# A change to a kernel

A Trainium2 kernel in raw Bass. Each change is traced through the code before it is run; then its result is given, and at the end why.

## The inputs

From the reference program:

~~~python
D_MODEL = 1024
BATCH = 1
SEQ = 128
DEPTH = 2
DEC_BATCH = 1
DEC_SEQ = 512
PAST_LEN = 128
GRID_W = 64
D_SSM = 1024
HEAD_DIM_SSM = 64
N_HEADS_SSM = D_SSM // HEAD_DIM_SSM
N_GROUPS_SSM = 4
D_STATE = 128
D_CONV = 5
SSD_CHUNK = 128
CONV_DIM = D_SSM + 2 * N_GROUPS_SSM * D_STATE
D_GMLP = 1024
N_GROUPS_GMLP = 8
GMLP_GROUP_DIM = D_GMLP // N_GROUPS_GMLP
GMLP_CHUNK = 128
IN_SIZES = (CONV_DIM, D_SSM, 2 * N_HEADS_SSM, D_GMLP, D_GMLP, D_GMLP, D_MODEL, D_MODEL)
D_IN = CONV_DIM + D_SSM + 2 * N_HEADS_SSM + 3 * D_GMLP + 2 * D_MODEL
EPS = 1e-6
kernel_name = 'hybrid_ssd_gmlp_diffusion_step'
_drawn_inputs = setup_inputs
def setup_inputs(seed: int = 0) -> dict:
    key = jax.random.key(seed)
    ks = jax.random.split(key, 24)
    nrm = jax.random.normal
    f32 = jnp.float32
    dt_lo = CONV_DIM + D_SSM
    dt_hi = dt_lo + 2 * N_HEADS_SSM
    w_in = nrm(ks[5], (DEPTH, D_MODEL, D_IN), f32) * D_MODEL ** -0.5
    w_in = w_in.at[:, :, dt_lo:dt_hi].multiply(0.1)
    dt_init = jnp.exp(jax.random.uniform(ks[8], (DEPTH, 2, N_HEADS_SSM), f32,
                                         np.log(1e-3), np.log(1e-1)))
    dt_bias = dt_init + jnp.log(-jnp.expm1(-dt_init))
    return {
        'x_prompt': nrm(ks[0], (BATCH, SEQ, D_MODEL), f32),
        'x_sample': nrm(ks[1], (DEC_BATCH, DEC_SEQ, D_MODEL), f32),
        'state_ssm': 0.5 * nrm(ks[2], (DEC_BATCH, DEPTH, 2, N_HEADS_SSM, HEAD_DIM_SSM, D_STATE), f32),
        'c': nrm(ks[3], (DEC_BATCH, D_MODEL), f32),
        'c_ctx': nrm(ks[4], (D_MODEL,), f32),
        'w_ada': nrm(ks[6], (DEPTH, D_MODEL, 3 * D_MODEL), f32) * 0.5 * D_MODEL ** -0.5,
        'b_ada': 0.01 * nrm(ks[7], (DEPTH, 3 * D_MODEL), f32),
        'norm_w': 1.0 + 0.1 * nrm(ks[9], (DEPTH, D_MODEL), f32),
        'w_in': w_in,
        'conv_w': nrm(ks[10], (DEPTH, D_CONV, CONV_DIM), f32) * D_CONV ** -0.5,
        'conv_b': 0.01 * nrm(ks[11], (DEPTH, CONV_DIM), f32),
        'dt_bias': dt_bias,
        'a_log': jnp.log(jax.random.uniform(ks[12], (DEPTH, 2, N_HEADS_SSM), f32, 1.0, 16.0)),
        'd_skip': 1.0 + 0.1 * nrm(ks[13], (DEPTH, N_HEADS_SSM), f32),
        'ssm_norm_w': 1.0 + 0.1 * nrm(ks[14], (DEPTH, D_SSM), f32),
        'w_out_m': nrm(ks[15], (DEPTH, D_SSM, D_MODEL), f32) * D_SSM ** -0.5,
        'sgu_ln_w': 1.0 + 0.1 * nrm(ks[16], (DEPTH, D_GMLP), f32),
        'sgu_ln_b': 0.1 * nrm(ks[17], (DEPTH, D_GMLP), f32),
        'w_sp': nrm(ks[18], (DEPTH, N_GROUPS_GMLP, GMLP_CHUNK, GMLP_CHUNK), f32) * GMLP_CHUNK ** -0.5,
        'b_sp': 1.0 + 0.1 * nrm(ks[19], (DEPTH, N_GROUPS_GMLP, GMLP_CHUNK), f32),
        'w_out_g': nrm(ks[20], (DEPTH, D_GMLP, D_MODEL), f32) * D_GMLP ** -0.5,
        'w_out': nrm(ks[21], (DEPTH, D_MODEL, D_MODEL), f32) * D_MODEL ** -0.5,
        'final_norm_w': 1.0 + 0.1 * nrm(ks[22], (D_MODEL,), f32),
    }
def setup_inputs(seed=0):
    import zlib
    import numpy as np
    out = dict(_drawn_inputs(seed))
    spreads = {}
    factors = {'conv_b': 2.886,
     'd_skip': 12.576,
     'sgu_ln_w': 5.518,
     'sgu_ln_b': 4.897,
     'b_sp': 5.325,
     'ssm_norm_w': 2.768}
    for name, (base, spread) in spreads.items():
        noise = np.random.default_rng([zlib.crc32(name.encode()), seed]).standard_normal(out[name].shape)
        drawn = base * np.exp(spread * noise) if base else spread * noise
        out[name] = __import__('jax').numpy.asarray(drawn.astype(out[name].dtype))
    for name, factor in factors.items():
        out[name] = (out[name] * factor).astype(out[name].dtype)
    return out
~~~

## The kernel

This version passes the check below. Parts that the changes do not touch are left out, as marked.

~~~python
from contextlib import ExitStack
import concourse.bass as bass
from concourse import mybir
P = 128
DEPTH, DM = 2, 1024
KC = DM // P
CTX, LAT = 128, 512
TOK = CTX + LAT
HALF = TOK // 2
GW, GH = 64, LAT // 64
NCH = TOK // P
NH, HD, NG = 16, 64, 4
HPG = NH // NG
GC = HPG * HD
TAPS = 5
PAD = TAPS // 2
CW = CTX + PAD + LAT
LAT0 = CTX + PAD
RAW = CW + 2 * PAD
PITCH = (RAW + 7) // 8 * 8
NCONV = 16
EPS = 1e-6
N_TILES = 1 + NCONV + 8 + 16 + 8 + 32 + 8
DT_AT = 1
LAST = ((0, 2), (2, 5))
V_AT = (2, 5, 8, 11, 14, 17, 20, 24)
CONV_AT = tuple(p for p in range(25) if p != DT_AT and p not in V_AT)
T_UZ, T_G, T_ZM, T_M, T_OUT = 25, 41, 57, 65, 81
RAWT, NRAW = 4, 2
DTG = 4
WQ = 4
def weight_at(p):
    if p == DT_AT:
        return 0
    if p in CONV_AT:
        return 1 + CONV_AT.index(p)
    if p in V_AT:
        return 17 + V_AT.index(p)
    if p >= T_OUT or p < T_G:
        return p
    if p >= T_M:
        return 51 + 4 * ((p - T_M) // 2) + (p - T_M) % 2
    if p >= T_ZM:
        return 41 + p - T_ZM
    return 49 + 4 * ((p - T_G) // 2) + (p - T_G) % 2
F32 = mybir.dt.float32
F32R = mybir.dt.float32r
ALU = mybir.AluOpType
ACT = mybir.ActivationFunctionType
AXX = mybir.AxisListType.X
A_UNITS = [(c, g) for g in range(NG) for c in range(NCH)]
B_UNITS = [(c, g) for c in range(NCH) for g in range(NG)]
NU = len(A_UNITS)
A_AT = [(19 + a, 2) for a in range(7)] + [(26 + a // 3, 2 + 3 * (a % 3)) for a in range(14)]
X_AT = [(p + 2, 8 if p + 1 in V_AT else 5) for p in CONV_AT[8:]]
VT_AT = [(p + 1, 6 if p < RAWT else 3) for p in V_AT]
PBB_AT = (27, 8)
SP_AT = [(30, 4), (31, 4), (32, 4), (34, 4), (36, 4), (38, 4), (39, 6), (40, 6)]
B_AT = [divmod(8 * T_G + 6 * b, 8) for b in range(NU + 2)]
B_AT = [(T_G - 2, 4), (T_G - 1, 8)] + [(p, k + 1) for p, k in B_AT[2:]]
STANDS = sorted([(at, "a", n) for n, at in enumerate(A_AT)] + [(at, "x", n) for n, at in enumerate(X_AT)]
                + [(at, "v", n) for n, at in enumerate(VT_AT)] + [(PBB_AT, "pbb", 0)]
                + [(at, "sp", n) for n, at in enumerate(SP_AT)] + [(at, "b", n) for n, at in enumerate(B_AT)])
TPS = [(what, n) for at, what, n in STANDS if what in ("x", "v")]
def stands(p):
    return [(at[1], what, n) for at, what, n in STANDS if at[0] == p]
def tp_no(what, n):
    return TPS.index((what, n)) + 1
JOBS_FIRST = [(0, q, h) for h in (0, 1) for q in (1, 0)]
NF = len(JOBS_FIRST)
JOBS_LATER = [(0, 2, 0), (0, 2, 1)] + [(1, q, h) for q in (1, 0, 2) for h in (0, 1)]
ADA_AT = [[T_ZM + n + 4 for n in range(5)] + [T_M + n + 1 for n in range(15)] + [T_OUT + n + 1 for n in range(4)],
          [T_M + n + 1 for n in range(8)]]
ADA_BASE = (0, 24)
JOB_AT = [{T_M: 1, T_M + 4: 2, T_M + 8: 3, T_M + 12: 4, T_OUT + 1: 5, T_OUT + 5: 6}, {T_M + 6: 7, T_M + 10: 8}]
def ada_step(L, p):
    return ADA_BASE[L] + ADA_AT[L].index(p + 1) if p + 1 in ADA_AT[L] else None
def order_act():
    out = [(8 * (T_UZ + n + 1), "uz", n) for n in range(16)] + [(8 * (T_G + 2 * j + 1), "glg", j) for j in range(8)]
    out += [(8 * p + k + 0.5, what, n) for (p, k), what, n in STANDS if p > T_UZ and what in ("a", "b")]
    out += [(8 * 28 + 4, "root", 0)] + [(8 * p + k + 5, "yghi", j) for j, (p, k) in enumerate(SP_AT)]
    return [(what, n) for at, what, n in sorted(out)]
def order_dve():
    out = [(8 * (T_UZ + n + 1) + 1, "uz", n) for n in range(1, 16, 2)]
    out += [(8 * (T_G + 2 * j + 2) + 1, "og", j) for j in range(8)]
    out += [(8 * p + k, "a", n) for n, (p, k) in enumerate(A_AT) if 9 <= n < NU]
    out += [(8 * 26 + 3 + 3 * c, "bn", c) for c in range(NCH)] + [(8 * 27 + 7.5, "var", 0), (8 * 28 + 5, "rv", 0),
                                                                             (8 * 28 + 1.5, "pbb", 0)]
    out += [(8 * 28 + 6 + 3 * c, "ln", c) for c in range(NCH)] + [(8 * (31 + i) + 1.5, "scan", i) for i in range(6)]
    for j, (p, k) in enumerate(SP_AT):
        out += [(8 * p + k + 4, "sp", j), (8 * p + k + 7, "yglo", j)]
    out += [(8 * p + k, "b", n) for n, (p, k) in enumerate(B_AT)]
    return [(what, n) for at, what, n in sorted(out)]
class Chain:
    def __init__(self, eng, sem):
        self.eng, self.sem, self.n = eng, sem, 0
    def mark(self, ins):
        ins.then_inc(self.sem, 1)
        self.n += 1
        return self.n
    def wait(self, n=None):
        self.eng.wait_ge(self.sem, self.n if n is None else n)
    def link(self, ins):
        self.mark(ins)
        self.wait()
def build(nc, xT, wts, wada, cT, bada, normw, finalw, ssmw, convw, dtb, alog, dskip, lnw, lnb,
          wsp, bsp, h0, yT, st_out, x_mid, cum_dram):
    ctx = ExitStack()
    mga_dram = nc.dram_tensor("mga_dram", (P, KC, TOK), F32, kind="Internal").ap()
    xf_dram = nc.dram_tensor("xf_dram", (P, KC, TOK), F32, kind="Internal").ap()
    ex_dram = nc.dram_tensor("ex_dram", (DEPTH, NG, 2, HPG, TOK), F32, kind="Internal").ap()
    pos = [1152]
    def region(nbytes):
        at = pos[0]
        pos[0] += (nbytes + 31) // 32 * 32
        assert pos[0] <= nc.sbuf_usable_end, pos[0]
        return at
    def place(name, shape, at, dt=F32):
        return nc.alloc_sbuf_tensor_at(name, shape, dt, offset=at)
    def new(name, shape, dt=F32):
        n = 4
        for s in shape[1:]:
            n *= s
        return place(name, shape, region(n), dt)
    ACTB = KC * TOK * 4
# ... lines 126 to 129 left out
    w_st = new("w_st", [P, 2, KC * P])
    w_hi = new("w_hi", [P, 2, KC * P], F32R)
# ... lines 132 to 140 left out
    uz = place("uz", [P, KC, TOK], r_uz)
# ... lines 142 to 219 left out
    acc = [ctx.enter_context(nc.psum_tensor(f"acc{i}", [P, 2, 512], F32)) for i in range(2)]
    X = [ctx.enter_context(nc.psum_tensor(f"X{i}", [P, 512], F32)) for i in range(4)]
    def sem(name):
        return ctx.enter_context(nc.semaphore(name))
    w_landed = [sem("w_landed0"), sem("w_landed1")]
    w_split, tile_done, w_go = sem("w_split"), sem("tile_done"), sem("w_go")
# ... lines 226 to 233 left out
    row_mm, row_out, job_read = sem("row_mm"), sem("row_out"), sem("job_read")
# ... lines 235 to 260 left out
    sel_ready, vraw_ready, dtw_ready = sem("sel_ready"), sem("vraw_ready"), sem("dtw_ready")
# ... lines 262 to 266 left out
    s_act, s_dve, s_pool = sem("s_act"), sem("s_dve"), sem("s_pool")
    def ada_first(n):
        return ada_pre[:, n, :, :] if n < 4 * NF - 1 else ada_st[:, 0, :, :]
    def job_rows(n):
        return acc[n][:, 0, :] if n < 2 else X[2][:, :]
    def acc_of(t):
        return acc[t % 2]
    def f(ap):
        return ap.bitcast(F32)
    def chunk_off(c):
        return 0 if c == 0 else LAT0 + P * (c - 1)
    def xcols(pair, c):
        return pair[1][:, 0:P] if c == 0 else pair[0][:, P * (c - 1):P * c]
    def sq_base(n):
        return 7 * n - max(n - 1, 0) // 2
    def evacuated(eng, t):
        eng.wait_ge(acc_free[t % 2], t // 2 + 1)
    def halves(buf):
        return buf[:, 0:TOK].rearrange("p (b n) -> p b n", b=2)
    block = ctx.enter_context(nc.Block())
    @block.sync
    def _(sp):
        def weight(t, slot):
            src = wts[t // N_TILES * N_TILES + weight_at(t % N_TILES), :, :]
            sp.dma_start(w_st[:, slot, :], src).then_inc(w_landed[slot], 16)
        def ada(n):
            if n >= 2:
                sp.wait_ge(ada_used, n - 1)
            L, q, hf = JOBS_LATER[n // 4]
            sp.dma_start(ada_st[:, n % 2, :, :], wada[L, q, hf, n % 4, :, :, :]).then_inc(ada_in[n % 2], 16)
        def load_consts():
            for dst, src in ((convw_sb, convw), (dtb_sb, dtb), (ea, alog), (finalw_sb, finalw), (ssmw_sb, ssmw),
                             (dskip_sb, dskip), (lnw_sb, lnw)):
                dst = dst[0:32] if dst is dtb_sb else dst[:]
                sp.dma_start(dst, src).then_inc(consts_in, 16)
        sp.dma_start(c_sb[:, :, :], cT).then_inc(c_in, 16)
        sp.dma_start(xr[:, 0:KC // 2, :], xT[:, 0:KC // 2, :]).then_inc(x_half, 16)
        sp.dma_start(xr[:, KC // 2:KC, :], xT[:, KC // 2:KC, :]).then_inc(x_in, 16)
        sp.dma_start(bada_sb[:, :, :], bada).then_inc(norm_in, 16)
        sp.dma_start(normw_sb[:, :, :], normw).then_inc(norm_in, 16)
        for n in range(4 * NF):
            L, q, hf = JOBS_FIRST[n // 4]
            sp.dma_start(ada_first(n), wada[L, q, hf, n % 4, :, :, :]).then_inc(pre_in[n // 2], 16)
            if n in (7, 11):
                weight(n // 11, n // 11)
        load_consts()
        for t in range(2, DEPTH * N_TILES):
            L, p = divmod(t, N_TILES)
            sp.wait_ge(w_split, WQ * (t - 1))
            weight(t, t % 2)
            j = (p - T_G - 5) // 2
            if 0 <= j < KC and p == T_G + 2 * j + 5:
                evacuated(sp, L * N_TILES + T_G + 2 * j + 1)
                sp.dma_start(mga_dram[:, j, :], c_buf[(1, 4)[j % 2]][:, :]).then_inc(mga_out[j % 2], 16)
            if p == T_ZM + 1:
                sp.wait_ge(tile_done, L * N_TILES + T_ZM)
                for half in xf_stored:
                    sp.wait_ge(half, 32 * KC // 2 * (L + 1))
                for i, k in enumerate((slice(0, KC // 2), slice(KC // 2, KC))):
                    sp.dma_start(xf[:, k, :], xf_dram[:, k, :]).then_inc(xf_in[i], 16)
            if p == T_ZM + 5:
                sp.wait_ge(tile_done, L * N_TILES + T_ZM)
                for half in mga_out:
                    sp.wait_ge(half, 16 * KC // 2 * (L + 1))
                sp.dma_start(mga[:, :, :], mga_dram).then_inc(mga_in, 16)
            for i in range(len(ADA_AT[L])):
                if p == (ADA_AT[L][i - 2] + 3 if i >= 2 else T_ZM + 3):
                    if i == 0:
                        sp.wait_ge(y_out, NU * (L + 1))
                    ada(ADA_BASE[L] + i)
        for k in range(KC):
            sp.wait_ge(fin_ready, k + 1)
            sp.dma_start(yT[:, k, :], xr[:, k, :]).then_inc(out_done, 16)
        sp.wait_ge(out_done, 16 * KC)
        sp.wait_ge(st_stored, 32 * NG * DEPTH)
        sp.wait_ge(x_stored, 16)
    @block.gpsimd
    def _(pool):
        own = Chain(pool, s_pool)
        nc.gpsimd.memset(tri[:, :, :], 1.0)
        nc.gpsimd.memset(maskb[:, :], 1.0)
        nc.gpsimd.memset(ident[:, :], 0.0)
        nc.gpsimd.memset(ones[:, :], 1.0)
        own.link(nc.gpsimd.memset(eps_sb[:, :], EPS))
        for d in range(2):
            nc.gpsimd.affine_select(out=tri[:, d, :], in_=tri[:, d, :], compare_op=ALU.is_ge, fill=0.0,
                                    base=-d, pattern=[[1, P]], channel_multiplier=-1)
        nc.gpsimd.affine_select(out=maskb[:, :], in_=maskb[:, :], compare_op=ALU.is_ge, fill=0.0,
                                base=0, pattern=[[-1, P]], channel_multiplier=1)
        nc.gpsimd.affine_select(out=ident[:, :], in_=ident[:, :], compare_op=ALU.not_equal, fill=1.0,
                                base=0, pattern=[[-1, P]], channel_multiplier=1).then_inc(consts_made, 1)
        def quarter(slot, q):
            return slice(KC * P // WQ * q, KC * P // WQ * (q + 1))
        def split(slot, landed, done):
            pool.wait_ge(w_landed[slot], landed)
            if done is not None:
                pool.wait_ge(tile_done, done)
                pool.sem_inc(w_go, 1)
        def split_hi(slot, q):
            cols = quarter(slot, q)
            nc.gpsimd.tensor_copy(w_hi[:, slot, cols], w_st[:, slot, cols]).then_inc(s_pool, 1)
        def split_lo(slot, q, n):
            cols = quarter(slot, q)
            pool.wait_ge(s_pool, n)
            nc.gpsimd.tensor_tensor(w_lo[:, slot, cols], w_st[:, slot, cols], f(w_hi[:, slot, cols]),
                                    ALU.subtract).then_inc(w_split, 1)
        base = own.n
        for slot in range(2):
            split(slot, 16, None)
            split_hi(slot, 0)
            for q in range(WQ):
                if q + 1 < WQ:
                    split_hi(slot, q + 1)
                split_lo(slot, q, base + WQ * slot + q + 1)
        with pool.Fori(1, DEPTH * N_TILES // 2) as i:
            for slot in range(2):
                split(slot, 16 * i + 16, 2 * i + slot - 1)
                split_hi(slot, 0)
                for q in range(WQ):
                    if q + 1 < WQ:
                        split_hi(slot, q + 1)
                    split_lo(slot, q, 2 * WQ * i + (base + WQ * slot + q + 1))
    @block.tensor
    def _(pe):
        mm = nc.tensor.matmul
        def tile(t, hi, lo, ready=None, hooks=(), more=0):
            if t >= 2:
                pe.wait_ge(acc_free[t % 2], t // 2)
            for k in range(KC):
                last = chunk(t, k, hi, lo, ready, more)
                if k == KC - 1:
                    last.then_inc(tile_done, 1)
                for at, hook in hooks:
                    if at == k + 1:
                        hook()
        def split_in(t, k):
            if k * WQ % KC == 0:
                pe.wait_ge(w_split, WQ * t + k * WQ // KC + 1)
        def chunk(t, k, hi, lo, ready=None, more=0):
            a, s, cols = acc_of(t), t % 2, slice(k * P, (k + 1) * P)
            split_in(t, k)
            for n, (w, x) in enumerate(((w_hi, hi), (w_lo, hi), (w_hi, lo))):
                if ready is not None and n != 1:
                    pe.wait_ge(ready[n // 2], 8 * ready[2] + k + 1)
                for hf in range(2):
                    n1 = HALF + hf * more
                    last = mm(a[:, hf, 0:n1], w[:, s, cols], x[:, k, hf * HALF:hf * HALF + n1],
                              start=(k == 0 and n == 0), stop=(k == KC - 1 and n == 2))
            return last
        def dt_chunk(t, k, hi, lo, more=0):
            a, s = acc_of(t), t % 2
            for x in (hi, lo):
                for hf in range(2):
                    n1 = HALF + hf * more
                    last = mm(a[0:64, hf, 0:n1], w_hi[:, s, k * P:k * P + 64], x[:, k, hf * HALF:hf * HALF + n1],
                              start=(k == 0 and x is hi), stop=(k == KC - 1 and x is lo))
            return last
        def dt_tile(t, hi, lo, more=0):
            pe.wait_ge(dtw_ready, t // N_TILES + 1)
            if t >= 2:
                pe.wait_ge(acc_free[t % 2], t // 2)
            for k in range(KC):
                last = dt_chunk(t, k, hi, lo, more)
            last.then_inc(tile_done, 1)
        def opening(hi, lo):
            ready = (hhi_ready, h_ready, 0)
            for k in range(KC // 2):
                chunk(0, k, hi, lo, ready)
                if k == 1:
                    first_mm(2)
            first_tp(2)
            pe.wait_ge(dtw_ready, 1)
            for k in range(KC // 2):
                dt_chunk(1, k, hi, lo)
                if k == 1:
                    first_mm(3)
            first_tp(3)
            for k in range(KC // 2, KC):
                last = chunk(0, k, hi, lo, ready)
            last.then_inc(tile_done, 1)
            for k in range(KC // 2, KC):
                last = dt_chunk(1, k, hi, lo)
            last.then_inc(tile_done, 1)
        def job_mm(n):
            pe.wait_ge(ada_used, 4 * n)
            pe.wait_ge(job_read, NF + n - 1)
            for v in range(2):
                for j in range(4):
                    last = nc.tensor.transpose(X[2 + v][:, P * j:P * (j + 1)], ada_acc[n % 2][:, v, P * j:P * (j + 1)],
                                               ident[:, :])
            last.then_inc(ada_mm, 1)
        def keep_pace(n):
            for _ in range(n):
                mm(acc[0][:, 1, 0:2 * P], ident[:, :], tri[:, :, :].rearrange("p d n -> p (d n)"), start=True, stop=True)
        def first_mm(n):
            pe.wait_ge(sc_ready, 1)
            at = 4 * n
            if n == 2:
                pe.wait_ge(job_read, 1)
            if n == 3:
                pe.wait_ge(row_out, 3)
            for k in range(KC):
                j = k % DTG
                if n == 0 and k == DTG:
                    keep_pace(2)
                if j == 0:
                    pe.wait_ge(pre_in[(at + k // 2) // 2], 32)
                last = mm(job_rows(n)[32 * j:32 * j + 32, :], scp[:, k, :], ada_first(at + k // 2)[:, k % 2, :],
                          start=(k < DTG), stop=(k >= DTG))
            last.then_inc(row_mm, 1)
        def first_tp(n):
            pe.wait_ge(row_out, n + 1)
            if n > 1:
                pe.wait_ge(job_read, n)
            for j in range(4):
                last = mm(X[min(2 + n, 3)][:, 0:8].rearrange("p (v j) -> p j v", v=2)[:, j, :],
                          ada_row[:, n % 2, P * j:P * (j + 1)], sel[:, 0:2], start=True, stop=True)
            last.then_inc(ada_mm, 1)
        def stat_mm(n):
            pe.wait_ge(ssq_ready, n + 1)
            for c in range(NCH):
                last = mm(X[0][:, c:c + 1], ssq[:, P * c:P * (c + 1)], ones[:, 0:1], start=True, stop=True)
            last.then_inc(stat_ready, 1)
        def stat_part(n):
            pe.wait_ge(ssq_ready, n + 1)
            for c in range(NCH):
                last = mm(X[0][:, c:c + 1], ssq[:, P * c:P * (c + 1)], ones[:, 0:1], start=True, stop=True)
            last.then_inc(part_ready, 1)
        def stat_last(n):
            pe.wait_ge(part_out, n // 2)
            pe.wait_ge(sq_ready, 8 * n + KC)
            for c in range(NCH):
                last = mm(X[0][:, 8 + c:9 + c], c_buf[3][:, P * c:P * (c + 1)], ones[:, 0:1], start=True, stop=True)
            last.then_inc(stat_ready, 1)
        def last_tile(t, hi, lo):
            pe.wait_ge(acc_free[t % 2], t // 2)
            a, s = acc_of(t), t % 2
            for part, (c0, c1) in enumerate(LAST):
                rows = slice(P * c0, P * c1)
                for k in range(KC):
                    if part == 0:
                        split_in(t, k)
                    cols = slice(k * P, (k + 1) * P)
                    for n, (w, x) in enumerate(((w_hi, hi), (w_lo, hi), (w_hi, lo))):
                        last = mm(a[:, part, 0:P * (c1 - c0)], w[:, s, cols], x[:, k, rows],
                                  start=(k == 0 and n == 0), stop=(k == KC - 1 and n == 2))
# ... lines 513 to 521 left out
        def last_sums(part):
            pe.wait_ge(part_out, DEPTH)
            pe.wait_ge(sq_ready, 8 * 2 * DEPTH + KC + part)
            for c in range(*LAST[part]):
                last = mm(X[0][:, 8 + c:9 + c], c_buf[3][:, P * c:P * (c + 1)], ones[:, 0:1], start=True, stop=True)
            last.then_inc(stat_ready, 1)
        def last_bc(part):
            pe.wait_ge(rstd_ready, 2 * DEPTH + 1 + part)
            c0, c1 = LAST[part]
            for c in range(c0, c1):
                last = nc.tensor.transpose(X[1 + part][:, P * (c - c0):P * (c - c0 + 1)],
                                           rst[:, 1, c:c + 1].broadcast_to([P, P]), ident[:, :])
            last.then_inc(rbc_ready, 1)
        def stat_bc(n):
            pe.wait_ge(rstd_ready, n + 1)
            for c in range(NCH):
                last = nc.tensor.transpose(xcols((X[0], X[1]), c), rst[:, 1, c:c + 1].broadcast_to([P, P]), ident[:, :])
            last.then_inc(rbc_ready, 1)
        def transposes(src, n):
            if n > 1:
                pe.wait_ge(tp_out, n - 1)
            for c in range(NCH):
                last = nc.tensor.transpose(xcols((X[0], X[1]), c), src(c), ident[:, :])
            last.then_inc(tp_ready, 1)
        def dt_transposes(L):
            pe.wait_ge(dtrow_ready, L + 1)
            for c in range(NCH):
                last = mm(X[2][:, 32 * c:32 * (c + 1)], c_buf[0][0:64, P * c:P * (c + 1)], sel[0:64, :],
                          start=True, stop=True)
            last.then_inc(tmT_ready, 1)
            if L == 0:
                pe.wait_ge(diag_ready, 1)
                mm(X[3][:, 0:32 * DEPTH], ones[0:32, :], ea_diag[:, :, :].rearrange("p l h -> p (l h)"),
                   start=True, stop=True).then_inc(ea_mm, 1)
# ... lines 556 to 586 left out
        def b_burst(L, b):
            base = NU * L
            if b >= 2:
                u = b - 2
                c, g = B_UNITS[u]
                s = u % 2
                pe.wait_ge(m_ready, base + u + 1)
                if u > 0:
                    pe.wait_ge(y_out, base + u)
                if u == HPG:
                    pe.wait_ge(scan_done, L + 1)
# ... lines 598 to 613 left out
            if b < NU:
# ... lines 615 to 618 left out
                else:
                    pe.wait_ge(gm_ready, base + b)
                mm(X[2][:, 0:P], bc[:, g, off:off + P], bc[:, 4 + g, off:off + P],
                   start=True, stop=True).then_inc(fbg_ready, 1)
        def pbb_products(L):
            pe.wait_ge(wsp_in, 48 * (L + 1))
            pe.wait_ge(tp_out, 16 * (L + 1))
            for i in range(2):
                last = mm(X[i][:, :], ones[:, :], wsp_sb[:, 4 * i:4 * i + 4, :].rearrange("p g n -> p (g n)"),
                          start=True, stop=True)
            last.then_inc(pbb_mm, 1)
        def spatial(L, g):
            if g == 0:
                pe.wait_ge(ln_ready, NCH * (L + 1))
                pe.wait_ge(pbb_ready, L + 1)
            else:
                pe.wait_ge(sp_used, 8 * L + g)
            for c in range(NCH):
                last = mm(xcols((X[0], X[1]), c), v_tok[:, g, c, :], wsp_sb[:, g, :],
                          start=True, stop=True)
            last.then_inc(sp_mm, 1)
        pe.wait_ge(consts_made, 1)
        pe.wait_ge(sel_ready, 1)
        keep_pace(12)
        first_mm(0)
        stat_mm(0)
        first_tp(0)
        stat_bc(0)
        first_mm(1)
        keep_pace(3)
        first_tp(1)
        keep_pace(2)
        for L in range(DEPTH):
            T0 = L * N_TILES
            h = (h_hi, h_lo)
            def x_transposes(j):
                pe.wait_ge(conv_done, NCONV * L + 9 + j)
                transposes(lambda c: xo[:, j % 2, chunk_off(c):chunk_off(c) + P], 16 * L + tp_no("x", j))
            def v_transposes(j):
                if L > 0 and V_AT[j] < RAWT:
                    pe.wait_ge(hpre_ready, 8 * (L + 1))
                    pe.wait_ge(vraw_ready, L)
                else:
                    evacuated(pe, T0 + V_AT[j])
                transposes(lambda c: c_buf[j % 2][:, P * c:P * (c + 1)], 16 * L + tp_no("v", j))
            def stand(what, n):
                return lambda: {"a": lambda: a_burst(L, n), "x": lambda: x_transposes(n),
                                "v": lambda: v_transposes(n), "pbb": lambda: pbb_products(L),
                                "sp": lambda: spatial(L, n), "b": lambda: b_burst(L, n)}[what]()
            def within(p):
                return [(k, stand(what, n)) for k, what, n in stands(p)]
            if L == 0:
                opening(*h)
            else:
                pe.wait_ge(sh_ready, 2 * L)
                tile(T0, p_hi, p_lo, ready=(phi_ready, plo_ready, L - 1), more=2,
                     hooks=[(4, lambda: stat_last(2 * L)), (6, lambda: stat_bc(2 * L))])
            for p in range(1 if L > 0 else DT_AT + 1, T_G):
                hooks = within(p)
                if p == DT_AT + 1:
                    hooks = [(6, lambda: dt_transposes(L))]
                raw_rows = L > 0 and p < RAWT
                rows, more = ((p_hi, p_lo), 2) if raw_rows else (h, 0)
                if p == DT_AT:
# ... lines 683 to 713 left out
    def _(act):
        own = Chain(act, s_act)
        A = nc.scalar.activation
        def free(t, ins):
            ins.then_inc(acc_free[t % 2], 1)
        def pieces(a, dst_ctx, dst_lat, L, parts=P):
            n0 = (HALF - CTX) // GW
            if L % 2 == 0:
                lat = dst_lat.rearrange("p (r w) -> p r w", w=GW)
            else:
                lat = dst_lat.rearrange("p (w r) -> p r w", r=GH)
            return [(dst_ctx, a[0:parts, 0, 0:CTX]),
                    (lat[:, 0:n0, :], a[0:parts, 0, CTX:HALF].rearrange("p (r w) -> p r w", w=GW)),
                    (lat[:, n0:GH, :], a[0:parts, 1, 0:HALF].rearrange("p (r w) -> p r w", w=GW))]
        def root(n):
            if n % 2 == 1 or n == 0:
                act.wait_ge(stat_ready, n + 1)
                A(rst[:, 0, :], X[0][:, 0:NCH], ACT.Sqrt, scale=1.0 / DM, bias=eps_sb[:, 0:1]).then_inc(root_ready, 1)
            else:
                act.wait_ge(sum_ready, n // 2)
                A(rst[:, 0, :], rst[:, 0, :], ACT.Sqrt, scale=1.0 / DM, bias=eps_sb[:, 0:1]).then_inc(root_ready, 1)
        def part_copy(n):
            act.wait_ge(part_ready, n // 2)
            A(rst[:, 0, :], X[0][:, 0:NCH], ACT.Copy).then_inc(part_out, 1)
        def rs_copy(n):
            act.wait_ge(rbc_ready, n + 1)
            A(c_buf[4][:, CTX:TOK], X[0][:, :], ACT.Copy)
            A(c_buf[4][:, 0:CTX], X[1][:, 0:P], ACT.Copy).then_inc(rs_ready, 1)
        def warm_root():
            own.link(A(warm[:, :], eps_sb[:, :], ACT.Sqrt))
        def square(n, k, src):
            if k >= 2:
                act.wait_ge(sq_used, sq_base(n) + k - 1)
            elif n > 0:
                act.wait_ge(stat_ready, n)
            A(c_buf[2 + k % 2][:, :], src, ACT.Square).then_inc(sq_ready, 1)
        def tp_copy(dst, n):
            act.wait_ge(tp_ready, n)
            A(dst[:, 1:NCH, :], X[0][:, :].rearrange("p (c n) -> p c n", n=P), ACT.Copy)
            A(dst[:, 0, :], X[1][:, 0:P], ACT.Copy).then_inc(tp_out, 1)
        act.wait_ge(c_in, 16)
        A(sc[:, 0, :, :], c_sb[:, :, :], ACT.Tanh, scale=0.5).then_inc(ct_ready, 1)
        def row_copy(n):
            act.wait_ge(row_mm, n + 1)
            if n >= 2:
                act.wait_ge(ada_mm, n - 1)
            A(ada_row[:, n % 2, :], job_rows(n), ACT.Copy).then_inc(row_out, 1)
        act.wait_ge(x_half, 16)
        for k in range(KC):
            if k == KC // 2:
                act.wait_ge(x_in, 16)
            square(0, k, xr[:, k, :])
        warm_root()
        row_copy(0)
        root(0)
        row_copy(1)
        for L in range(DEPTH):
            T0 = L * N_TILES
            def h_high(k):
                act.wait_ge(hpre_ready, 8 * L + k + 1)
                for v, cols in ((0, slice(0, CTX)), (1, slice(CTX, TOK))):
                    last = A(h_hi[:, k, cols], h_pre[:, k, cols], ACT.Identity, bias=mods[:, 3 * L, v, k:k + 1])
                last.then_inc(hhi_ready, 1)
            def dt_exp():
                act.wait_ge(dte_arg, L + 1)
                A(dtx[:, 0, :, :], dtx[:, 0, :, :], ACT.Exp, scale=-1.0).then_inc(dte_ready, 1)
            def dt_log():
                act.wait_ge(dtu_ready, L + 1)
                A(dtx[:, 2, :, :], dtx[:, 1, :, :], ACT.Ln).then_inc(dtl_ready, 1)
            def raw_row(i):
                r = raw[:, i % 2, :]
                return r[:, PAD:PAD + CTX], r[:, PAD + LAT0:PAD + LAT0 + LAT]
            dt_row = c_buf[0][0:64, 0:CTX], c_buf[0][0:64, CTX:TOK]
            def dt_weights():
                t = T0 + DT_AT
                act.wait_ge(w_split, WQ * (t + 1))
                hi, lo = (w[:, t % 2, :].rearrange("p (k n) -> p k n", n=P) for w in (w_hi, w_lo))
                A(hi[:, :, 32:64], lo[:, :, 0:32], ACT.Copy).then_inc(dtw_ready, 1)
            if L == 0:
                act.wait_ge(job_read, 2)
                for k in range(KC // 2):
                    h_high(k)
                row_copy(2)
                dt_weights()
                row_copy(3)
                act.wait_ge(job_read, NF)
                for k in range(KC // 2, KC):
                    h_high(k)
                act.wait_ge(consts_in, 16 * 7)
                A(ea[:, :], ea[:, :], ACT.Exp).then_inc(ea_ready, 1)
            else:
                dt_weights()
                root(2 * L)
                rs_copy(2 * L)
                h_high(0)
                act.wait_ge(pads_ready, L + 1)
                def raw_conv(i, p):
                    evacuated(act, T0 + p)
                    for n, (dst, src) in enumerate(pieces(halves(c_buf[3 - p % 2]), *raw_row(i), L)):
                        last = A(dst, src, ACT.Identity, bias=bsh[:, p, min(n, 1):min(n, 1) + 1])
                    last.then_inc(raw_ready, 1)
                raw_conv(0, CONV_AT[0])
                evacuated(act, T0 + DT_AT)
                for n, (dst, src) in enumerate(pieces(halves(c_buf[2]), *dt_row, L, 64)):
                    last = A(dst, src, ACT.Identity, bias=bsh[0:64, DT_AT, min(n, 1):min(n, 1) + 1])
                last.then_inc(dtrow_ready, 1)
                for k in range(1, KC):
# ... lines 821 to 847 left out
            def x_copy(j):
                if L > 0 and j == 0:
                    act.wait_ge(x_stored, 16)
                tp_copy(x_tok[:, :, P * j:P * (j + 1)], 16 * L + tp_no("x", j))
                act.dma_start(xf_dram[:, j, 0:CTX], xo[:, j % 2, 0:CTX]).then_inc(xf_stored[j % 2], 16)
                act.dma_start(xf_dram[:, j, CTX:TOK], xo[:, j % 2, LAT0:LAT0 + LAT]).then_inc(xf_stored[j % 2], 16)
            def v_copy(j):
                tp_copy(v_tok[:, j, :, :], 16 * L + tp_no("v", j))
            def conv_tanh(i):
                n = NCONV * L + i
                act.wait_ge(cv_ready, n + 1)
                if n > 0:
                    act.wait_ge(conv_done, n)
                A(cvt[:, 0:CW], cv[:, i % 2, 0:CW], ACT.Tanh).then_inc(cvt_ready, 1)
            def copies(p):
                for k, what, n in stands(p):
                    if what == "x":
                        x_copy(n)
                    elif what == "v":
                        v_copy(n)
                    elif what == "a":
                        a_copies(n)
# ... lines 870 to 945 left out
            def load_cum(b):
                c, g = B_UNITS[b]
                for d in range(2):
                    h = NH * d + HPG * g
                    act.dma_start(cum_bc[b % 2][:, d, :, :],
                                  cum_dram[L, h:h + HPG, P * c:P * (c + 1)].partition_broadcast(P))\
                        .then_inc(cum_in[b % 2], 16)
            def load_ex(u):
                c, g = B_UNITS[u]
                rows = ex_dram[L, g, :, :, P * c:P * (c + 1)].rearrange("d (i e) t -> e (d i) t", e=2)
                for e in range(2):
                    act.dma_start(ex_bc[u % 2][HD * e:HD * (e + 1), :, :].rearrange("p d (i t) -> p (d i) t", t=P),
                                  rows[e].partition_broadcast(HD)).then_inc(ex_in[u % 2], 16)
# ... lines 959 to 1025 left out
            def merge_hi(k):
                act.wait_ge(mg_ready, 8 * L + k + 1)
                A(mh_hi[:, k, :], mg[:, k, :], ACT.Copy).then_inc(mhi_ready, 1)
# ... lines 1029 to 1073 left out
    def _(dve):
        own = Chain(dve, s_dve)
        TT, STT, TS = nc.vector.tensor_tensor, nc.vector.scalar_tensor_tensor, nc.vector.tensor_scalar
        def free(t, ins):
            ins.then_inc(acc_free[t % 2], 1)
        def per_head(ap, w):
            return ap.unsqueeze(2).broadcast_to([P, ap.shape[1], w])
# ... lines 1081 to 1120 left out
        def add_square(n, k):
            dve.wait_ge(sq_ready, 8 * n + k + 1)
            src = c_buf[2 + k % 2][:, :]
            ins = nc.vector.tensor_copy(ssq[:, :], src) if k == 0 else TT(ssq[:, :], ssq[:, :], src, ALU.add)
            if k < KC - (1 if n % 2 or n == 0 else 2):
                ins.then_inc(sq_used, 1)
                dve.wait_ge(sq_used, sq_base(n) + k + 1)
            else:
                ins.then_inc(ssq_ready, 1)
        def rstd(n):
            dve.wait_ge(root_ready, n + 1)
            nc.vector.reciprocal(rst[:, 1, :], rst[:, 0, :]).then_inc(rstd_ready, 1)
# ... lines 1133 to 1146 left out
        for L in range(DEPTH):
# ... lines 1148 to 1151 left out
            SEG = ((0, slice(0, CTX), X[1][:, 0:CTX]), (1, slice(CTX, TOK), X[0][:, 0:LAT]))
            def h_low(k):
                dve.wait_ge(hhi_ready, 8 * L + k + 1)
                for v, cols, r in SEG:
                    last = STT(out=h_lo[:, k, cols], in0=h_pre[:, k, cols], scalar=mods[:, 3 * L, v, k:k + 1],
                               in1=f(h_hi[:, k, cols]), op0=ALU.add, op1=ALU.subtract)
                last.then_inc(h_ready, 1)
            def before(k):
                for v, cols, r in SEG:
                    last = STT(out=h_pre[:, k, cols], in0=xr[:, k, cols], scalar=amul[:, L, v, k:k + 1],
                               in1=r, op0=ALU.mult, op1=ALU.mult)
                last.then_inc(hpre_ready, 1)
# ... lines 1164 to 1212 left out
            def dt_abs():
                dve.wait_ge(tmT_ready, L + 1)
                own.link(nc.vector.tensor_copy(dtv, X[2][:, 0:32 * NCH].rearrange("p (c h) -> p c h", h=32)))
                STT(out=e, in0=dtv, scalar=-1.0, in1=dtv, op0=ALU.mult, op1=ALU.max).then_inc(dte_arg, 1)
            def dt_plus():
                dve.wait_ge(dte_ready, L + 1)
                TS(u, e, 1.0, None, ALU.add).then_inc(dtu_ready, 1)
                dve.wait_ge(dtu_ready, L + 1)
                STT(out=e, in0=u, scalar=1.0, in1=e, op0=ALU.subtract, op1=ALU.subtract)
            def dt_finish():
                dve.wait_ge(dtl_ready, L + 1)
                own.link(nc.vector.reciprocal(u, u))
                own.link(TT(e, e, u, ALU.mult))
                own.link(TT(lu, lu, e, ALU.subtract))
                own.link(STT(out=tm[:, :, 0:32], in0=dtv, scalar=0.0, in1=lu, op0=ALU.max, op1=ALU.add))
                STT(out=tm[:, :, 32:64], in0=tm[:, :, 0:32], scalar=-1.0,
                    in1=ea_bc[:, L, :].unsqueeze(1).broadcast_to([P, NCH, 32]), op0=ALU.mult, op1=ALU.mult)\
                    .then_inc(tm_ready, 1)
            def decay_args():
                dve.wait_ge(cum_mm, L + 1)
                cf = X[3][:, 0:80].rearrange("p (c h) -> p c h", h=NH)
                eb = X[3][:, 80:160].rearrange("p (c h) -> p c h", h=NH)
                tot = X[3][:, 160:320].rearrange("p (c d h) -> p d c h", d=2, h=NH)
                TS(ncf[:, :, :], cf, -1.0, None, ALU.mult)
                nc.vector.tensor_copy(ebs[:, :, :], eb)
                nc.vector.tensor_copy(ex[:, 1, :, :], eb)
                nc.vector.tensor_copy(ex[:, 2, :, :], tot[:, 0])
                own.link(nc.vector.tensor_copy(ex[:, 3, :, :], tot[:, 1]))
                TT(ex[:, 0, :, :], ex[:, 2, :, :], ncf[:, :, :], ALU.add).then_inc(ex_arg, 1)
            def cum_rows():
                for at, sign in ((0, 1.0), (32, -1.0), (64, 1.0)):
                    rows = slice(at, at + NH)
                    TS(cum_t[rows, P:TOK], X[2][rows, :], sign, None, ALU.mult)
                    last = TS(cum_t[rows, 0:P], X[3][rows, 320:320 + P], sign, None, ALU.mult)
                last.then_inc(cum_ready, 1)
            def state_weights():
                dve.wait_ge(ex_ready, L + 1)
                for d in range(2):
                    last = TT(ex[:, d, :, :], ex[:, d, :, :], tm[:, :, NH * d:NH * (d + 1)], ALU.mult)
                own.link(last)
            def a_unit(a):
                c, g = A_UNITS[a]
                n = NU * L + a
                dve.wait_ge(tp_out, 16 * L + tp_no("x", 2 * g + 1))
                if a >= 2:
                    dve.wait_ge(s_mm, n - 1)
                xg = x_tok[:, c, g * GC:(g + 1) * GC].rearrange("p (h w) -> p h w", w=HD)
                for d in range(2):
                    last = TT(xw[:, a % 2, d, :, :], xg, per_head(ex[:, d, c, HPG * g:HPG * (g + 1)], HD), ALU.mult)
                last.then_inc(xw_ready, 1)
# ... lines 1263 to 1388 left out
            for what, n in order_dve():
# ... lines 1390 to 1427 left out
                elif what == "yglo":
                    dve.wait_ge(yghi_ready, 8 * L + n + 1)
                    TT(yg_lo[:, n, :], c_buf[4][:, :], f(yg_hi[:, n, :]), ALU.subtract).then_inc(yg_ready, 1)
                elif what == "og":
                    t = T0 + T_G + 2 * n + 1
# ... lines 1433 to 1442 left out
            def later(p):
                n = ada_step(L, p)
                if n is not None:
                    ada(4 + n)
# ... lines 1447 to 1452 left out
            for j in range(8):
# ... lines 1454 to 1479 left out
                STT(out=ym_lo[:, j, :], in0=c_buf[1][:, :], scalar=ssmw_sb[:, L, j:j + 1], in1=f(ym_hi[:, j, :]),
                    op0=ALU.mult, op1=ALU.subtract).then_inc(ym_ready, 1)
                later(T_ZM + j)
            def merge_lo(k):
                dve.wait_ge(mhi_ready, 8 * L + k + 1)
                TT(mh_lo[:, k, :], mg[:, k, :], f(mh_hi[:, k, :]), ALU.subtract).then_inc(mh_ready, 1)
            rstd(2 * L + 1)
            for j in range(8):
# ... lines 1488 to 1510 left out
            for j in range(8):
# ... lines 1512 to 1526 left out
                if L < DEPTH - 1:
# ... lines 1528 to 1532 left out
                    if j == 6:
                        dve.wait_ge(sh_ready, 2 * L + 1)
                        TT(p_lo[:, :, TOK:TOK + 2], mods[:, 3 * (L + 1), :, :].rearrange("p v k -> p k v"),
                           f(p_hi[:, :, TOK:TOK + 2]), ALU.subtract).then_inc(sh_ready, 1)
                later(T_OUT + j)
        t, gate = DEPTH * N_TILES - 1, mods[:, 3 * DEPTH - 1, :, KC - 1:KC]
        def last_evac(v, part, at, cols):
            n = cols.stop - cols.start
            return STT(out=xr[:, KC - 1, cols], in0=acc_of(t)[:, part, at:at + n], scalar=gate[:, v, :],
                       in1=xr[:, KC - 1, cols], op0=ALU.mult, op1=ALU.add)
        def last_rstd(part):
            c0, c1 = LAST[part]
            dve.wait_ge(stat_ready, 2 * DEPTH + 1 + part)
            TT(rst[:, 0, c0:c1], rst[:, 0, c0:c1], X[0][:, 8 + c0:8 + c1], ALU.add).then_inc(sum_ready, 1)
            dve.wait_ge(root_ready, 2 * DEPTH + 1 + part)
            nc.vector.reciprocal(rst[:, 1, c0:c1], rst[:, 0, c0:c1]).then_inc(rstd_ready, 1)
        def last_scale(part, k):
            c0, c1 = LAST[part]
            rows = slice(P * c0, P * c1)
            return STT(out=xr[:, k, rows], in0=xr[:, k, rows], scalar=finalw_sb[:, k:k + 1],
                       in1=X[1 + part][:, 0:P * (c1 - c0)], op0=ALU.mult, op1=ALU.mult)
# ... lines 1554 to 1573 left out
def kernel(**inputs):
    import numpy as np
    import concourse.bacc as bacc
    from concourse.bass_utils import run_bass_kernel_spmd
    a = {k: np.asarray(v) for k, v in inputs.items()}
    f32 = np.float32
    def tiles(w):
        L, _, n = w.shape
        return w.reshape(L, KC, P, n // P, P).transpose(0, 3, 2, 1, 4).reshape(L, n // P, P, KC * P)
    def cols(v):
        v = v.reshape(v.shape[:-1] + (v.shape[-1] // P, P))
        return np.ascontiguousarray(np.moveaxis(v, -1, 0))
    w_in = a["w_in"]
    s = np.cumsum([0, NCONV * P, DM, 32, DM, DM, DM, DM, DM])
    part = [w_in[:, :, s[i]:s[i + 1]] for i in range(8)]
    xbc, zm, dt, u, v, zg, glm, glg = part
    dt = np.concatenate([dt, np.zeros((DEPTH, DM, P - 32), f32)], axis=2)
    xbc_t, zm_t, u_t, v_t, zg_t, glm_t, glg_t = (tiles(w) for w in (xbc, zm, u, v, zg, glm, glg))
    om_t, og_t, out_t = tiles(a["w_out_m"]), tiles(a["w_out_g"]), tiles(a["w_out"])
    uz = np.stack([u_t, zg_t], axis=2).reshape(DEPTH, 16, P, KC * P)
    s5 = np.stack([glg_t, og_t, glm_t, om_t], axis=2).reshape(DEPTH, 32, P, KC * P)
    wts = np.concatenate([tiles(dt), xbc_t[:, 8:], xbc_t[:, :8], v_t, uz, zm_t, s5, out_t], axis=1)
    wts = wts.reshape(DEPTH * N_TILES, P, KC * P)
    wada = a["w_ada"].reshape(DEPTH, 4, 2, P, 3, 2, 512).transpose(0, 4, 5, 1, 3, 2, 6)
    x = np.concatenate([a["x_prompt"][0], a["x_sample"][0]], axis=0)
    xT = x.T.reshape(KC, P, TOK).transpose(1, 0, 2)
    conv = np.concatenate([a["conv_w"], a["conv_b"][:, None, :]], axis=1)
    conv = conv.reshape(DEPTH, TAPS + 1, NCONV, P).transpose(3, 0, 2, 1)
    h0 = a["state_ssm"][0].reshape(DEPTH, 2, DM, P).transpose(0, 1, 3, 2)
    ins = {
        "xT": xT, "wts": wts, "wada": wada,
        "cT": cols(np.stack([a["c_ctx"], a["c"][0]])).transpose(0, 2, 1),
        "bada": cols(a["b_ada"].reshape(DEPTH * 3, DM)), "normw": cols(a["norm_w"]),
        "finalw": cols(a["final_norm_w"]), "ssmw": cols(a["ssm_norm_w"]), "convw": conv,
        "dtb": a["dt_bias"].reshape(DEPTH, 32).T, "alog": a["a_log"].reshape(DEPTH, 32).T,
        "dskip": np.broadcast_to(a["d_skip"][None], (P, DEPTH, NH)), "lnw": cols(a["sgu_ln_w"]),
        "lnb": a["sgu_ln_b"], "wsp": a["w_sp"].transpose(0, 3, 1, 2), "bsp": a["b_sp"].reshape(DEPTH, DM),
        "h0": h0,
    }
    ins = {k: np.ascontiguousarray(v) for k, v in ins.items()}
    nc = bacc.Bacc("TRN2", target_bir_lowering=False, num_devices=1, dynamic_dma_scratch_size=1024)
    aps = {k: nc.dram_tensor(f"in_{k}", v.shape, F32, kind="ExternalInput").ap() for k, v in ins.items()}
    yT = nc.dram_tensor("yT", (P, KC, TOK), F32, kind="ExternalOutput").ap()
    st = nc.dram_tensor("st", (DEPTH, 2, P, DM), F32, kind="ExternalOutput").ap()
    x_mid = nc.dram_tensor("x_mid", (P, KC, TOK), F32, kind="Internal").ap()
    cum_dram = nc.dram_tensor("cum_dram", (DEPTH, 2 * NH, TOK), F32, kind="Internal").ap()
    build(nc, **aps, yT=yT, st_out=st, x_mid=x_mid, cum_dram=cum_dram)
    r = run_bass_kernel_spmd(nc, [{f"in_{k}": v for k, v in ins.items()}], core_ids=[0])
    y = np.asarray(r.results[0]["yT"]).transpose(1, 0, 2).reshape(DM, TOK).T
    new = np.asarray(r.results[0]["st"]).transpose(0, 1, 3, 2).reshape(1, DEPTH, 2, NH, HD, P)
    return (np.ascontiguousarray(y[None, :CTX]), np.ascontiguousarray(y[None, CTX:]), np.ascontiguousarray(new))
~~~

## The check

Each version is built for the chip and then run in the instruction-level simulator with its race detector on. The run must end, and the outputs must be finite and agree with the reference within bounds. A version can fail by a data race, a semaphore race, a deadlock, NaN or inf, wrong values, a read of memory that it has not written, or a refusal by the build. The simulator fills memory that was never written with NaN and refuses most reads of bytes that still belong to an earlier tile. The race detector takes semaphore waits and drains, with what follows from them, as order. Queue order serves between TensorE's matmuls and transposes, except in the row-tile case below; on another engine it does not order a compute instruction's write after an earlier compute instruction's read, whatever the distance. It also counts as data races, when nothing orders them, two engines on one PSUM bank and 32-partition quadrant, reads included; two matmuls from different row tiles of one tiling mode into one bank and quadrant; and two Pool instructions in which different Q7 cores both read or both write the same 16 partitions, the cores being counted from each operand's start partition. A wait on an engine's compute instruction covers its earlier compute instructions. Most reads of SBUF or PSUM bytes last written under another tensor's name are refused, padding included.

## Change 1, to the kernel above

~~~diff
--- before.py
+++ after.py
@@ -371,13 +371,18 @@
             nc.gpsimd.tensor_tensor(w_lo[:, slot, cols], w_st[:, slot, cols], f(w_hi[:, slot, cols]),
                                     ALU.subtract).then_inc(w_split, 1)
         base = own.n
-        for slot in range(2):
-            split(slot, 16, None)
-            split_hi(slot, 0)
-            for q in range(WQ):
-                if q + 1 < WQ:
-                    split_hi(slot, q + 1)
-                split_lo(slot, q, base + WQ * slot + q + 1)
+        split(0, 16, None)
+        split_hi(0, 0)
+        for q in range(WQ):
+            if q + 1 < WQ:
+                split_hi(0, q + 1)
+            split_lo(0, q, base + q + 1)
+        split(1, 16, None)
+        dt_st, dt_hl = (w[:, 1, :].rearrange("p (k n) -> p k n", n=P) for w in (w_st, w_hi))
+        nc.gpsimd.tensor_copy(dt_hl[:, :, 0:32], dt_st[:, :, 0:32]).then_inc(s_pool, WQ)
+        pool.wait_ge(s_pool, base + 2 * WQ)
+        nc.gpsimd.tensor_tensor(dt_hl[:, :, 32:64], dt_st[:, :, 0:32], f(dt_hl[:, :, 0:32]), ALU.subtract)\
+            .then_inc(w_split, WQ)
         with pool.Fori(1, DEPTH * N_TILES // 2) as i:
             for slot in range(2):
                 split(slot, 16 * i + 16, 2 * i + slot - 1)
@@ -422,7 +427,7 @@
                               start=(k == 0 and x is hi), stop=(k == KC - 1 and x is lo))
             return last
         def dt_tile(t, hi, lo, more=0):
-            pe.wait_ge(dtw_ready, t // N_TILES + 1)
+            pe.wait_ge(dtw_ready, t // N_TILES)
             if t >= 2:
                 pe.wait_ge(acc_free[t % 2], t // 2)
             for k in range(KC):
@@ -435,12 +440,11 @@
                 if k == 1:
                     first_mm(2)
             first_tp(2)
-            pe.wait_ge(dtw_ready, 1)
+            pe.wait_ge(w_split, 2 * WQ)
             for k in range(KC // 2):
                 dt_chunk(1, k, hi, lo)
-                if k == 1:
-                    first_mm(3)
-            first_tp(3)
+                if k < 2:
+                    (first_mm, first_tp)[k](3)
             for k in range(KC // 2, KC):
                 last = chunk(0, k, hi, lo, ready)
             last.then_inc(tile_done, 1)
@@ -458,22 +462,21 @@
         def keep_pace(n):
             for _ in range(n):
                 mm(acc[0][:, 1, 0:2 * P], ident[:, :], tri[:, :, :].rearrange("p d n -> p (d n)"), start=True, stop=True)
-        def first_mm(n):
+        def first_mm(n, ks=range(KC)):
             pe.wait_ge(sc_ready, 1)
             at = 4 * n
             if n == 2:
                 pe.wait_ge(job_read, 1)
             if n == 3:
                 pe.wait_ge(row_out, 3)
-            for k in range(KC):
+            for k in ks:
                 j = k % DTG
-                if n == 0 and k == DTG:
-                    keep_pace(2)
                 if j == 0:
                     pe.wait_ge(pre_in[(at + k // 2) // 2], 32)
                 last = mm(job_rows(n)[32 * j:32 * j + 32, :], scp[:, k, :], ada_first(at + k // 2)[:, k % 2, :],
                           start=(k < DTG), stop=(k >= DTG))
-            last.then_inc(row_mm, 1)
+            if k == KC - 1:
+                last.then_inc(row_mm, 1)
         def first_tp(n):
             pe.wait_ge(row_out, n + 1)
             if n > 1:
@@ -639,13 +642,17 @@
             last.then_inc(sp_mm, 1)
         pe.wait_ge(consts_made, 1)
         pe.wait_ge(sel_ready, 1)
-        keep_pace(12)
-        first_mm(0)
+        keep_pace(17)
+        first_mm(0, range(DTG))
         stat_mm(0)
+        first_mm(0, range(DTG, KC))
+        keep_pace(2)
+        stat_bc(0)
+        first_mm(1, range(DTG))
         first_tp(0)
-        stat_bc(0)
-        first_mm(1)
-        keep_pace(3)
+        keep_pace(2)
+        first_mm(1, range(DTG, KC))
+        keep_pace(2)
         first_tp(1)
         keep_pace(2)
         for L in range(DEPTH):
@@ -764,8 +771,8 @@
                 act.wait_ge(x_in, 16)
             square(0, k, xr[:, k, :])
         warm_root()
+        root(0)
         row_copy(0)
-        root(0)
         row_copy(1)
         for L in range(DEPTH):
             T0 = L * N_TILES
@@ -794,7 +801,6 @@
                 for k in range(KC // 2):
                     h_high(k)
                 row_copy(2)
-                dt_weights()
                 row_copy(3)
                 act.wait_ge(job_read, NF)
                 for k in range(KC // 2, KC):
~~~

### Trace

1. The hunks, in order.
   - Pool prologue: slot 0 keeps the quartered split. Slot 1 becomes one copy `w_st`→`w_hi` of columns 0:32 of each block and one subtract into columns 32:64 of `w_hi`, with increments of WQ on `s_pool` and `w_split`.
   - `dt_tile`: the wait on `dtw_ready` drops by one.
   - `opening`: the wait on `dtw_ready` becomes `w_split >= 2*WQ`; `first_mm(3)` and `first_tp(3)` move to after k=0 and k=1.
   - `first_mm`: takes a range `ks`, loses its inner `keep_pace(2)`, and increments `row_mm` only when k reaches KC-1.
   - PE prologue: jobs 0 and 1 are cut into halves and `stat_mm(0)`, `stat_bc(0)` and `first_tp(0)` are reordered.
   - ACT: `root(0)` goes ahead of `row_copy(0)`; `dt_weights()` is dropped for L=0.

2. Which tile does slot 1 hold first? `weight(n // 11, n // 11)` at n=11 loads t=1 into slot 1, and `weight_at(1)` is 0 since DT_AT=1. `wts` starts with `tiles(dt)`, whose live columns are 0:32 and the rest zeros. So 32 columns per block are enough.

3. Are there readers of slot 1 bytes that are no longer written? `w_hi` columns 64:128 and all of `w_lo` slot 1 are unwritten for t=1. `dt_chunk` reads `w_hi[:, s, k*P:k*P+64]` only, which is exactly the two written ranges. `w_lo` slot 1 was read for t=1 by ACT's `dt_weights`, now gone at L=0. Tile t=3 has both rewritten by the loop at i=1, each quarter before PE's `split_in(3, k)` passes for the chunks that read it. No stale or unwritten read.

4. Same values? Formerly `w_lo` took st − hi and ACT copied columns 0:32 to `hi` 32:64. Now the subtract writes them there directly, and `w_hi` is F32R, so the output is rounded as the copy rounded it. Operands are SBUF, all start at partition 0, and the output columns do not overlap the input ones. The copy is awaited (`base + 2*WQ`) before the subtract reads it.

5. Semaphore totals. Slot 0 gives `s_pool` base+1..base+4 and the copy adds 4, making base+8. The loop at i=1, slot 0, q=0 waits for 8+base+1, as before; the last trip shifts by no unit. `w_split`: 4 from slot 0, then +4 = 8. SP at t=2 waits for 4, at t=3 for 8, the latter only after the subtract has read `w_st` slot 1.
   Could the +4 arrive before slot 0's fourth `w_split`? The subtract waits on the slot 1 copy, which follows slot 0's last `split_lo` on Pool, and a wait on an engine's compute instruction covers its earlier compute instructions. The order holds.
   Is a step of 4 legal on a Pool instruction? The Trainium skill's main page says compute semaphores step by 1, in a rule that contrasts them with DMA's 16. Whether a larger step is refused is not settled by any printed line; it is a residual risk.

6. `dtw_ready`. L=0 no longer increments; L=1 makes it 1. `dt_tile` runs for t=90, and 90 // 89 = 1, so it waits for 1 and gets ACT's L=1 `dt_weights`. At L=0 `opening` serves t=1 and the p loop starts at DT_AT+1=2. The wait on `w_split >= 8` orders PE's reads after both Pool writes. The Pool loop rewrites `w_hi` slot 1 after `tile_done >= 2*1+1-1 = 2`, that is after both tiles in `opening`.

7. `first_mm` in halves. Job 0: ks 0..3 waits `pre_in[0]`; ks 4..7 waits `pre_in[(0+2)//2] = pre_in[1]`. Job 1: `pre_in[2]` then `pre_in[3]`. Each half starts at j=0, so no wait is skipped. `row_mm` rises once per job, at k=7.
   Does anything between the halves clear their accumulation? Job 0 sits in `acc[0][:,0,:]`; between come `stat_mm(0)` writes to X[0]. Job 1 sits in `acc[1][:,0,:]`; between come `first_tp(0)` in X[2] and `keep_pace` in `acc[0][:,1]`. By the Trainium skill's PSUM page, a start clears one bank on the quadrants it writes, and none of these share a bank with an open job. The four j quadrants are independent. Closed.

8. Bank conflicts. `keep_pace(2)` after job 0 writes `acc[0][:,1]` while ACT's `row_copy(0)` reads `acc[0][:,0]`: two different 2 KiB banks. `stat_bc(0)` rewrites X[0] after `rstd_ready`, which follows `root_ready`, hence after ACT's read of X[0]. Chunk 0 writes `acc[0][:,0]` after `first_tp(0)` waited for `row_out` 1; `dt_chunk` writes `acc[1]` after `row_out` 2. Ordered.

9. Deadlock in the prologue? PE: job 0 first half needs `sc_ready`; `stat_mm(0)` needs `ssq_ready`, fed by ACT squares and DVE adds with no PE input. ACT: `root(0)` needs `stat_ready` 1, already issued before PE next blocks. PE then finishes job 0 with `row_mm` 1, and `stat_bc(0)` waits for `rstd_ready` 1 from DVE. Then `first_tp(0)` waits for `row_out` 1, which ACT gives after `root(0)`; `row_copy(1)` needs `row_mm` 2, given before `first_tp(1)`.
   One point depends on DVE: should it await `ada_mm` 1 (job_out) ahead of `rstd(0)`, `stat_bc(0)` would now block `first_tp(0)`. The DVE prologue lines 1133 to 1146 and job_out are left out, so this is not guessed; printed lines show no cycle.

10. `opening` at job 3. After `dt_chunk(1,0)`, `first_mm(3)` needs `row_out` 3 from `row_copy(2)`, already met since `first_tp(2)` waited for it. It writes X[2], whose last reader was that copy. After `dt_chunk(1,1)`, `first_tp(3)` needs `row_out` 4 and `job_read` 3. ACT's `row_copy(3)` needs `row_mm` 4 and `ada_mm` 2, both passed; `job_read` 3 follows job 2, whose `ada_mm` 3 precedes the dt chunks.
   h chunks 0..3 were already required by `chunk(0, 0..3)`, so nothing new is awaited on ACT or DVE. X[3] is rewritten after `job_read` 3. `acc[1]` and X[2] differ in bank, so the interleaved dt group keeps its bits. `ada_row[1]` is rewritten by `row_copy(3)` after `ada_mm` 2.

11. Weighing. The riskiest new access is PE's read of `w_hi` slot 1 columns 32:64, now written by Pool; it is closed by `pe.wait_ge(w_split, 2 * WQ)` with the WQ increment on the subtract. The residual doubts are the unseen DVE order before `stat_bc(0)` and the step of 4 on a compute semaphore. No printed line turns either into a fault, so the forecast is that the version passes.

Verdict before the run: it passes the check (chance of passing: 83 in 100).

### Result

The version passed the check. It also gave the right result on a Trainium2 chip.

## Why change 1 passed

A near version failed with a semaphore race:

~~~text
SemaphoreRace: SP (I-179) waits for semaphore $102 w_split >= 4, which can be met by Pool (I-685) (incremented it to 1), Pool (I-688) (incremented it to 2), Pool (I-691) (incremented it to 3), Pool (I-693) (incremented it to 4) and also by Pool (I-685) (incremented it to 1), Pool (I-688) (incremented it to 2), Pool (I-695) (incremented it to 8): on hardware the wait may pass after either.
~~~

From that version to this one (the hunks that bear on the fault; 4 others are left out):

~~~diff
--- before.py
+++ after.py
@@ -374,10 +372,4 @@
                                     ALU.subtract).then_inc(w_split, 1)
         base = own.n
-        split(1, 16, None)
-        dt_w = w_st[:, 1, 0:KC * 32].rearrange("p (k n) -> p k n", n=32)
-        dt_hl = w_hi[:, 1, :].rearrange("p (k n) -> p k n", n=P)
-        nc.gpsimd.tensor_copy(dt_hl[:, :, 0:32], dt_w).then_inc(s_pool, WQ)
-        pool.wait_ge(s_pool, base + WQ)
-        nc.gpsimd.tensor_tensor(dt_hl[:, :, 32:64], dt_w, f(dt_hl[:, :, 0:32]), ALU.subtract).then_inc(dtw_ready, 1)
         split(0, 16, None)
         split_hi(0, 0)
@@ -385,7 +377,11 @@
             if q + 1 < WQ:
                 split_hi(0, q + 1)
-            split_lo(0, q, base + WQ + q + 1)
-        pool.wait_ge(dtw_ready, 1)
-        pool.sem_inc(w_split, WQ)
+            split_lo(0, q, base + q + 1)
+        split(1, 16, None)
+        dt_st, dt_hl = (w[:, 1, :].rearrange("p (k n) -> p k n", n=P) for w in (w_st, w_hi))
+        nc.gpsimd.tensor_copy(dt_hl[:, :, 0:32], dt_st[:, :, 0:32]).then_inc(s_pool, WQ)
+        pool.wait_ge(s_pool, base + 2 * WQ)
+        nc.gpsimd.tensor_tensor(dt_hl[:, :, 32:64], dt_st[:, :, 0:32], f(dt_hl[:, :, 0:32]), ALU.subtract)\
+            .then_inc(w_split, WQ)
         with pool.Fori(1, DEPTH * N_TILES // 2) as i:
             for slot in range(2):
~~~

The fragile place is `w_split`: SP's `sp.wait_ge(w_split, WQ * (t - 1))` at t=2 waits for 4 before `weight` overwrites slot 0 of `w_st`. Those 4 must be the four `split_lo(0, q, ...)` increments.

The near version gave slot 1's share with `pool.wait_ge(dtw_ready, 1)` and `pool.sem_inc(w_split, WQ)`. That wait covers the dt subtract and Pool's compute before it, but not slot 0's splits, issued later. The message says the wait for 4 can be met by I-685, I-688 and I-695: two splits and an increment of 4 make 6. I-695 is likely the `sem_inc`.

The PSUM skill page says that a sequencer-only instruction waits only for earlier ones to be dispatched, so such an increment can precede unfinished work. SP could then overwrite `w_st` under the later subtracts.

Here the 4 ride on the slot 1 subtract, behind `pool.wait_ge(s_pool, base + 2 * WQ)`. Slot 0's `split_hi` calls give 4 and the slot 1 copy the other 4, so the wait needs that copy, which stands after slot 0's last `split_lo`. The check's rule that a wait on an engine's compute instruction covers its earlier compute instructions orders all four first. The earlier kernel incremented `w_split` by 1 from each `split_lo`, with slot 1's own `s_pool` waits after slot 0.

The trace in hindsight. Step 5 decided the case: it asked whether the +4 could arrive before slot 0's fourth increment, and closed it with the wait for the slot 1 copy. Step 11 names PE's read of columns 32:64 as the riskiest access, while the near run shows the fragile point was the count of 4 on SP's side, which step 5 had covered.

The result settles two open doubts: an increment of WQ on a Pool instruction was accepted by the build and by the simulator, and the chip run gave the right result; and the unseen DVE order before `stat_bc(0)` makes no deadlock. Step 9 rested there on left-out lines, and said so.

To carry over. When several increments on one semaphore are merged into one larger step, check that the step cannot land before the earlier increments a waiter counts. Look for a completion wait that covers them, since a standalone sequencer increment is not one, for a later compute instruction of the same engine that carries the step, or for an order that puts the step after the waiter's own wait.
